# A change to a kernel

A Trainium2 kernel in raw Bass. Each change is traced through the code before it is run; then its result is given, and at the end why.

## The inputs

From the reference program:

~~~python
D_MODEL = 1024
BATCH = 1
SEQ = 256
DEPTH = 2
HEAD_DIM = 64
H_SB = 4
H_DSA = 4
H_IDX = 4
D_IDX = 64
TOPK_MAX = 256
H_SW = 8
KV_SW = 2
WINDOW = 128
BLOCK = 128
N_BRANCH = 3
N_BUCKETS = 32
MAX_DISTANCE = 128
N_MEM = 256
H_X = 4
XHEAD_DIM = 128
D_FF_DENSE = (11 * D_MODEL) // 4
N_EXPERTS = 8
TOP_K_EXPERTS = 2
D_FF_EXPERT = (7 * D_MODEL) // 2
N_DENSE_LAYERS = (DEPTH + 1) // 2
N_MOE_LAYERS = DEPTH // 2
EPS = 1e-6
IN_SIZES = (
    H_SB * HEAD_DIM, H_SB * HEAD_DIM, H_SB * HEAD_DIM,
    H_DSA * HEAD_DIM, HEAD_DIM, HEAD_DIM,
    H_IDX * D_IDX, D_IDX, H_IDX,
    H_SW * HEAD_DIM, KV_SW * HEAD_DIM, KV_SW * HEAD_DIM,
    N_BRANCH * D_MODEL,
)
N_IN = sum(IN_SIZES)
kernel_name = 'hybrid_gated_sb_dsa_swa_moe'
_drawn_inputs = setup_inputs
def setup_inputs(seed: int = 0) -> dict:
    key = jax.random.key(seed)
    ks = iter(jax.random.split(key, 32))
    D = D_MODEL
    def nrm(shape, scale):
        return jax.random.normal(next(ks), shape, jnp.float32) * scale
    def gain(shape):
        return 1.0 + nrm(shape, 0.02)
    w_a = H_SB * HEAD_DIM
    w_b = H_DSA * HEAD_DIM
    w_c = H_SW * HEAD_DIM
    w_x = H_X * XHEAD_DIM
    return {
        'x': nrm((BATCH, SEQ, D), 1.0),
        'mem': nrm((BATCH, N_MEM, D), 1.0),
        'rel_bias': nrm((N_BUCKETS, H_DSA + H_SW), 0.2),
        'norm_mix': gain((DEPTH, D)),
        'w_in': nrm((DEPTH, D, N_IN), D ** -0.5),
        'b_gate': nrm((DEPTH, N_BRANCH, D), 0.02),
        'qn_dsa': gain((DEPTH, HEAD_DIM)),
        'kn_dsa': gain((DEPTH, HEAD_DIM)),
        'qn_swa': gain((DEPTH, HEAD_DIM)),
        'kn_swa': gain((DEPTH, HEAD_DIM)),
        'sinks': nrm((DEPTH, H_SW), 0.5),
        'w_pa': nrm((DEPTH, w_a, D), w_a ** -0.5),
        'w_pb': nrm((DEPTH, w_b, D), w_b ** -0.5),
        'w_pc': nrm((DEPTH, w_c, D), w_c ** -0.5),
        'w_out': nrm((DEPTH, D, D), D ** -0.5),
        'norm_x': gain((DEPTH, D)),
        'norm_mem': gain((DEPTH, D)),
        'w_xq': nrm((DEPTH, D, w_x), D ** -0.5),
        'w_xkv': nrm((DEPTH, D, 2 * w_x), D ** -0.5),
        'w_xo': nrm((DEPTH, w_x, D), w_x ** -0.5),
        'qn_x': gain((DEPTH, XHEAD_DIM)),
        'kn_x': gain((DEPTH, XHEAD_DIM)),
        'norm_ffn': gain((DEPTH, D)),
        'w_gu_dense': nrm((N_DENSE_LAYERS, D, 2 * D_FF_DENSE), D ** -0.5),
        'w_down_dense': nrm((N_DENSE_LAYERS, D_FF_DENSE, D), D_FF_DENSE ** -0.5),
        'w_router': nrm((N_MOE_LAYERS, D, N_EXPERTS), D ** -0.5),
        'w_gu_moe': nrm((N_MOE_LAYERS, N_EXPERTS, D, 2 * D_FF_EXPERT), D ** -0.5),
        'w_down_moe': nrm((N_MOE_LAYERS, N_EXPERTS, D_FF_EXPERT, D), D_FF_EXPERT ** -0.5),
    }
def setup_inputs(seed=0):
    import zlib
    import numpy as np
    out = dict(_drawn_inputs(seed))
    spreads = {}
    factors = {'b_gate': 2.764,
     'qn_dsa': 3.494,
     'kn_dsa': 2.748,
     'qn_swa': 8.0,
     'kn_swa': 8.0,
     'sinks': 16.479,
     'norm_x': 2.776,
     'qn_x': 3.154,
     'kn_x': 8.0}
    for name, (base, spread) in spreads.items():
        noise = np.random.default_rng([zlib.crc32(name.encode()), seed]).standard_normal(out[name].shape)
        drawn = base * np.exp(spread * noise) if base else spread * noise
        out[name] = __import__('jax').numpy.asarray(drawn.astype(out[name].dtype))
    for name, factor in factors.items():
        out[name] = (out[name] * factor).astype(out[name].dtype)
    return out
~~~

## The kernel

This version passes the check below. Parts that the changes do not touch are left out, as marked.

~~~python
import math
from contextlib import ExitStack
import concourse.bass as bass
from concourse import mybir
F32 = mybir.dt.float32
F32R = mybir.dt.float32r
I32 = mybir.dt.int32
U32 = mybir.dt.uint32
ALU = mybir.AluOpType
ACT = mybir.ActivationFunctionType
AX = mybir.AxisListType
P = 128
# ... lines 13 to 17 left out
SLOT = 2048
RING = 3
FC = 256
NB = 512
# ... lines 22 to 24 left out
COL = dict(qb=0, kb=256, qc=320, kc=832, qa=960, ka=1216, qi=1472, ki=1728, wi=1792, vb=1796, va=1860, vc=2116, g=2244)
# ... lines 26 to 37 left out
def build(nc, t, out):
    L = t["gate_bias"].shape[0]
    S, D = t["x"].shape[1:]
    TT = S // P
    KC = D // P
    F_DENSE = t["dense_tiles"].shape[0] // (3 * P) * FC
    N_EXP = t["w_router"].shape[2]
    F_MOE = t["moe_tiles"].shape[0] // (3 * P * N_EXP) * FC
    H = 12
    N_DENSE, N_MOE = F_DENSE // FC, F_MOE // FC
# ... lines 48 to 50 left out
    FFN0 = {}
# ... lines 52 to 60 left out
        FFN0[l] = len(plan)
# ... lines 62 to 69 left out
    def low_done(s):
        return ("lo_done", s + 1)
# ... lines 72 to 92 left out
    with ctx:
        def sb(name, shape, dt=F32):
            return ctx.enter_context(nc.sbuf_tensor(name, shape, dt))
        sems = {}
        def sem(name):
            if name not in sems:
                sems[name] = ctx.enter_context(nc.semaphore(name))
            return sems[name]
# ... lines 101 to 103 left out
        x_sb = sb("x_sb", [P, TT, D])
        z = sb("z", [P, TT, N_IN])
        scratch = sb("scratch", [P, 6144])
        hT_hi = sb("hT_hi", [P, KC, S], F32R)
        hT_lo = sb("hT_lo", [P, KC, S], F32R)
# ... lines 109 to 117 left out
        w_router = sb("w_router", [P, KC, N_EXP])
# ... lines 119 to 123 left out
        ident, after_tri, ones, before_tri, iota, causal_add = (consts[:, i, :] for i in range(6))
        ps = ctx.enter_context(nc.psum_tensor("ps", [P, 8, NB], F32))
        psf = ps[:, :, :].rearrange("p b n -> p (b n)")
        expert_rows = nc.dram_tensor("rows_of_experts", ((2 * N_EXP + 1) * P, D), F32, kind="Internal").ap()
        sc = scratch[:, :]
        xn = sc[:, 0:2048].rearrange("p (t d) -> p t d", t=TT)
        hTf = sc[:, 2048:4096].rearrange("p (k s) -> p k s", k=KC)
        mem_n = mem_kv
# ... lines 132 to 137 left out
        ss, var, rstd, tmp = st[:, 0:32], st[:, 32:64], st[:, 64:96], st[:, 96:128]
        mx, negm, rsum = st[:, 128:140], st[:, 140:152], st[:, 152:164]
        s8 = st[:, 164:176]
        norm_rs = st[:, 176:184]
        top_s8 = st[:, 184:192]
        half = st[:, 192:224]
        warm = st[:, 224:225]
# ... lines 145 to 161 left out
        MOE, MOE0 = 3 * N_MOE, FFN0[L - 1]
# ... lines 163 to 236 left out
        def clear_rows(pool, l):
            pool.memset(z[:, 0, 0:D], 0.0).then_inc(sem("z_zero"), 1)
            pool.wait_ge(sem("z_zero"), 1)
            pool.dma_start(expert_rows.rearrange("(b p) d -> p b d", p=P),
                           z[:, 0:1, 0:D].to_broadcast([P, 2 * N_EXP + 1, D])).then_inc(sem("rows_put"), 16)
        def load_rows(pool, block):
# ... lines 243 to 253 stand in the diff
                                        None).then_inc(sem("rows_out"), 16)
# ... lines 255 to 257 left out
            with pool.Fori(1, n_it) as m:
                pool.wait_ge(sem("rows_T"), m)
# ... lines 260 to 262 left out
            pool.wait_ge(sem("rows_T"), n_it)
# ... lines 264 to 293 left out
            pool.wait_ge(sem("mm_done"), 2)
# ... lines 295 to 305 left out
                    pool.wait_ge(sem("xo_T"), 2 * l)
# ... lines 307 to 319 left out
                act.wait_ge(sem("mm_done"), free_v)
# ... lines 321 to 325 left out
        def act_split_to(act, cnt, end):
            while cnt.n < end:
                s = cnt.n
                _, kcs, n = plan[s]
                act_split(act, place[s], kcs * n, full[s], s - RING + 1 if s >= RING else None)
                cnt.n += 1
        def dve_split_to(v, cnt, end):
            while cnt.n < end:
                s = cnt.n
                _, kcs, n = plan[s]
                dve_split(v, place[s], kcs * n, s + 1)
                cnt.n += 1
        def slots_of(name, l):
            nblk = dict(order)[name]
            k2 = 2 if name in ("in", "xkv", "gate", "out", "xq") else 1
            return blocks[name, l], nblk, k2
# ... lines 342 to 346 left out
        def dve_rsqrt(v, name, width, dst=None):
            c = rs_cols(name)
            v.drain()
            v.tensor_scalar(var[:, c], ss[:, c], 1.0 / width, EPS, ALU.mult, ALU.add)
            v.drain()
            v.tensor_scalar(tmp[:, c].bitcast(I32), var[:, c].bitcast(I32), 1, None, ALU.logical_shift_right)
            v.tensor_scalar(half[:, c], var[:, c], -0.5, None, ALU.mult)
            v.tensor_scalar(var[:, c], var[:, c], math.sqrt(0.375), None, ALU.mult)
            v.drain()
            v.tensor_scalar(rstd[:, c].bitcast(I32), tmp[:, c].bitcast(I32), -1, 0x5f3759df, ALU.mult, ALU.add)
            v.drain()
            v.tensor_tensor(tmp[:, c], rstd[:, c], rstd[:, c], ALU.mult)
            v.drain()
            v.tensor_tensor(tmp[:, c], tmp[:, c], var[:, c], ALU.mult)
            v.drain()
            v.scalar_tensor_tensor(tmp[:, c], tmp[:, c], 1.25 / math.sqrt(0.375), tmp[:, c], ALU.subtract, ALU.mult)
            v.drain()
            v.scalar_tensor_tensor(rstd[:, c], tmp[:, c], 1.875, rstd[:, c], ALU.add, ALU.mult)
            v.drain()
            v.tensor_tensor(tmp[:, c], rstd[:, c], rstd[:, c], ALU.mult)
            v.drain()
# ... lines 368 to 373 stand in the diff
            act.activation(tmp[:, c], var[:, c], ACT.Ln)
            act.drain()
            act.activation(rstd[:, c], tmp[:, c], ACT.Exp, scale=-0.5).then_inc(sem("heads_rs0"), 1)
        def dve_heads_newton(v, l):
# ... lines 378 to 380 left out
            v.drain()
# ... lines 382 to 391 stand in the diff
                by, count = evacs[blk][i]
# ... lines 393 to 401 left out
        def halves(nchunk=KC):
            return [(i, slice(i * nchunk // 2, (i + 1) * nchunk // 2)) for i in range(2)]
        psT = psf[:, 0:KC * S].rearrange("p (k s) -> p k s", k=KC)
        GAIN = {"mix": 0, "mem": 1, "x": 2, "ffn": 3}
        def gain_of(name, l, k):
            g = (GAIN[name] * L + l) * KC + k
            return gains[:, g:g + 1]
        psTT = [psf[:, at:at + KC * P].rearrange("p (k s) -> p k s", k=KC) for at in (0, 6 * NB)]
        def pe_turn_tile(pe, l, i):
            for b in range(2):
                by, count = evacs[blk0["xo", l] + b][i]
                pe.wait_ge(sem(by), count)
            for k in range(KC):
                ins = pe.transpose(psTT[i][:, k, :], x_sb[:, i, k * P:(k + 1) * P], ident)
            ins.then_inc(sem("ffn_T"), 1)
# ... lines 417 to 426 left out
                    ins = v.scalar_tensor_tensor(hT_lo[:, k, i * P:(i + 1) * P], psTT[i][:, k, :], gain_of("ffn", l, k),
                                                 hT_hi[:, k, i * P:(i + 1) * P].bitcast(F32), ALU.mult, ALU.subtract)
                ins.then_inc(sem("ffn_L"), 1)
        def act_hi_gain(act, name, l, dst, part=(0, 1)):
# ... lines 431 to 434 left out
                ins.then_inc(sem(name + "_H"), 1)
        def dve_lo_gain(v, name, l, hi, dst, part=(0, 1)):
            for i, ks in [halves()[h] for h in part]:
                v.wait_ge(sem(name + "_H"), 2 * l + i + 1)
                for k in range(ks.start, ks.stop):
                    ins = v.scalar_tensor_tensor(dst[:, k, :], turned(name, k), gain_of(name, l, k), hi[:, k, :].bitcast(F32),
                                                 ALU.mult, ALU.subtract)
                ins.then_inc(sem(name + "_L"), 1)
        def act_hi(act, name, l, src, ready, nchunk=KC, mm=None, dst=hT_hi):
            for i, ks in halves(nchunk):
                if mm is not None:
# ... lines 446 to 463 stand in the diff
                ins = pe.matmul(acc, hi[:, k, cols], wl, start=False, stop=stop and j == len(hk) - 1)
            return ins
        def pe_block_slot(pe, s, k0, first, final, blk, x_lo=None, hi=hT_hi, lo=hT_lo, between=None):
# ... lines 467 to 470 left out
            for i in range(TT):
# ... lines 472 to 474 left out
                ins = pe_products(pe, ps[:, LIN + i, 0:n], [(k0 + k, cols) for k in range(kcs)],
                                  [(wh[:, k, :], wl[:, k, :]) for k in range(kcs)], first, final, hi=hi, lo=lo,
                                  x_lo=x_lo if i == 0 else None, w_low=low_done(s) if i == 0 else None)
# ... lines 478 to 481 left out
            ins.then_inc(sem("mm_done"), 1)
        def pe_linear(pe, name, l, k0=0, h_ready=None, part=None, hi=hT_hi, lo=hT_lo, between=None):
# ... lines 484 to 488 left out
                    pe.wait_ge(sem(h_ready + "_H"), 2 * l + h + 1)
# ... lines 490 to 492 left out
        def dve_linear(v, cnt, name, l, take, limit, b0=0, b1=None):
# ... lines 494 to 499 left out
                take(b, 0).then_inc(sem("evac"), 1)
                ahead(dve_split_to, v, cnt, last, limit)
                v.wait_ge(sem("mm_done"), last + 1)
                take(b, 1).then_inc(sem("evac"), 1)
# ... lines 504 to 528 left out
                ins.then_inc(sem("mm_done"), 1)
# ... lines 530 to 541 left out
                            ins.then_inc(sem("mm_done"), 1)
# ... lines 543 to 563 left out
                ins.then_inc(sem("mm_done"), 1)
# ... lines 565 to 578 left out
                    ins.then_inc(sem("mm_done" if h else "down_half"), 1)
# ... lines 580 to 612 left out
                act.wait_ge(sem("mm_done"), c * 3 + (base + 1))
# ... lines 614 to 643 left out
        def pe_moe_down(pe, first, last, lo_v, aT_v, ring=None):
# ... lines 645 to 655 left out
            ins.then_inc(sem("mm_done"), 1)
        def pe_moe_gate_up(pe, par, k, ring, bank, lo_v, x_lo=None):
            pe.wait_ge(sem("hi_done"), lo_v)
            wh = w_hi[:, ring, :].rearrange("p (k n) -> p k n", k=4)
            wl = w_lo[:, ring, :].rearrange("p (k n) -> p k n", k=4)
            pe_products(pe, ps[:, bank, :], [(4 * k + q, col_of(par)) for q in range(4)],
                        [(wh[:, q, :], wl[:, q, :]) for q in range(4)], k == 0, k == 1, x_lo=x_lo, w_low=("lo_done", lo_v)) \
                .then_inc(sem("mm_done"), 1)
        def pe_moe_chunk(pe, ip, par, u, d, x_lo=None):
# ... lines 665 to 675 left out
        def pe_turn_rows(pe, n):
            pe.wait_ge(sem("xg_in"), n * 16)
            for k in range(KC):
                ins = pe.transpose(psG[:, k, :], xg_sb[:, k * P:(k + 1) * P], ident)
# ... lines 680 to 690 stand in the diff
            pe_turn_rows(pe, n + 1)
# ... lines 692 to 694 left out
                pe_moe_chunk(pe, ip, par, u, 1)
# ... lines 696 to 707 stand in the diff
            for i in range(TT):
                ins = pe.transpose(ps[:, 7, i * P:(i + 1) * P], last_hot[:, i, :], ident)
# ... lines 710 to 756 left out
        def act_moe_split(act, p, ring, full_v, free_v):
            act.wait_ge(sem(f"moe_full{p}"), full_v)
            act.wait_ge(sem("mm_done"), free_v)
            act.activation(w_hi[:, ring, :], moe_raw(p), ACT.Copy).then_inc(sem("hi_done"), 1)
        def act_silu(act, bank, mm_v):
            act.wait_ge(sem("mm_done"), mm_v)
            act.activation(silu_sb[:, 0, :], ps[:, bank, 0:FC], ACT.Silu).then_inc(sem("silu"), 1)
# ... lines 764 to 769 stand in the diff
        def act_y(act, mm_v):
            act.wait_ge(sem("mm_done"), mm_v)
            act.activation(y_sb, psf[:, 0:1024], ACT.Copy).then_inc(sem("y_sb"), 1)
        def act_expert(act, ip, par):
            off, coff, full, n = at(ip, par, MOE), at(ip, par, N_MOE), at(ip, par, MOE // 6 * 16), at(ip, par, 1)
            first = first_expert(ip, par)
# ... lines 776 to 782 left out
            def silu(u, d):
                skipped = first and isinstance(u, int) and 2 * u + d == 1
                act_silu(act, 5 - d, off + (u * 6 + (3 * d + MOE0 - 2 + skipped)))
            def aT(u, d):
# ... lines 787 to 793 stand in the diff
                    if isinstance(ip, int):
                        act.wait_ge(sem("last_T"), 1)
                        act.activation(last_to_token, ps[:, 7, 0:2 * P], ACT.Copy).then_inc(sem("last_to_token"), 1)
# ... lines 797 to 828 left out
        def dve_rows_lo(v, n, par):
            v.wait_ge(sem("hg_H"), n)
            v.tensor_tensor(hT_lo[:, :, col_of(par)], psG, hT_hi[:, :, col_of(par)].bitcast(F32), ALU.subtract) \
                .then_inc(sem("hg_L"), 1)
        def dve_expert(v, ip, par):
            off, coff, n = at(ip, par, MOE), at(ip, par, N_MOE), at(ip, par, 1)
            first = first_expert(ip, par)
# ... lines 836 to 840 left out
            def gated(u, d):
                dve_gated(v, 5 - d, coff + (u * 2 + (d + N_DENSE)))
            def aT(u, d):
# ... lines 844 to 850 stand in the diff
        def dve_moe(v):
# ... lines 852 to 862 left out
            for n in range(2 * TT):
                h, i = n // TT, n % TT
                dst = x_sb[:, i, h * NB:(h + 1) * NB]
# ... lines 866 to 875 left out
        IDX = {1: sc[:, 4608:5632].rearrange("p (h s) -> p h s", h=4),
# ... lines 877 to 899 left out
        xPT = sc[:, 2048:4096].rearrange("p (m h q) -> p m h q", m=2, h=4)
        psX = psf[:, 2048:4096].rearrange("p (g s) -> p g s", g=8)
        psXT = [psf[:, 1024 * i:1024 * i + 1024].rearrange("p (m h q) -> p m h q", m=2, h=4) for i in range(TT)]
# ... lines 903 to 905 left out
        gain_row = z_flat[:, 3 * SLOT + D:3 * SLOT + 2 * D]
# ... lines 907 to 911 left out
        psG = psf[:, 1024:2048].rearrange("p (k s) -> p k s", k=KC)
        rt = headsT[:, 8, 0:192]
        logits = rt[:, 0:16].rearrange("p (t e) -> p t e", t=TT)
# ... lines 915 to 1041 left out
        def pe_cross_keys(pe, l):
            pe.wait_ge(sem("k_normed"), l + 1)
            for h in range(4):
                for i in range(TT):
# ... lines 1046 to 1059 stand in the diff
                ins = pe.transpose(ps[:, i, h * P:(h + 1) * P], xq_n[:, i, h * P:(h + 1) * P], ident)
            ins.then_inc(sem("x_queries_T"), 1)
        def pe_queries(pe, l):
            s, blk = blocks["xq", l], blk0["xq", l]
            for i in range(TT):
                wait_evac(pe, blk - 1, i)
                for h in range(2):
                    x_lo = None
                    if i == 0:
                        pe.wait_ge(sem("x_H"), 2 * l + h + 1)
                        x_lo = ("x_L", 2 * l + h + 1)
                    ins = pe_tile_slot(pe, s + h, i, ps[:, LIN + i, :], 4 * h, h == 0, h == 1, x_lo, hi=o_hi, lo=o_lo)
                    if i == 1:
                        ins.then_inc(sem("mm_done"), 1)
# ... lines 1074 to 1088 left out
            ins.then_inc(sem("x_probs_T"), 1)
        def pe_cross_out(pe, l, i, heads):
            for h in heads:
                for m in range(2):
                    ins = pe.matmul(psXO[:, i, h, :], xv_n[:, m, h * P:(h + 1) * P],
                                    xPT[:, m, h, i * P:(i + 1) * P], start=m == 0, stop=m == 1)
            return ins
        def pe_cross(pe, l):
            pe.wait_ge(sem("x_kT"), l + 1)
            pe_cross_scores(pe, l, 0)
            pe_query_T(pe, l, 1)
# ... lines 1100 to 1119 stand in the diff
        def pe_idle_products(pe, n):
            for _ in range(n):
                pe.matmul(ps[:, 7, :], ident, x_sb[:, 0, 0:NB], start=True, stop=True)
        def pe_program(pe):
            pe.wait_ge(sem("ident_in"), 16)
            for l in range(L):
# ... lines 1126 to 1130 left out
                        pe.wait_ge(sem("ffn_added"), l)
                    else:
                        pe.wait_ge(sem("x1_in"), 16)
# ... lines 1134 to 1168 left out
                def turn_next():
                    pe.wait_ge(sem("ffn_half"), l + 1)
# ... lines 1171 to 1186 stand in the diff
            pe.matmul(ps[:, 6, 8:16], before_tri, chosen[:, 1, :], start=False, stop=True).then_inc(sem("ranks"), 1)
# ... lines 1188 to 1190 left out
        def act_memory(act, l, b, i):
            if i == 0:
                act.wait_ge(sem("tile0_done"), blk0["xkv", l] + b + 1)
            else:
                act.wait_ge(sem("mm_done"), blocks["xkv", l] + 2 * b + 2)
            act.activation(mem_kv[:, b, i * NB:(i + 1) * NB], ps[:, LIN + i, :], ACT.Copy,
                           scale=norm_rs[:, 2 + i:3 + i]).then_inc(sem("act_evac"), 1)
        def end_of(name, l):
            s, nblk, per = slots_of(name, l)
# ... lines 1200 to 1278 left out
        def act_cross(act, cnt, l):
            s, blk = blocks["xq", l], blk0["xq", l]
            for i in range(TT):
                wait_evac(act, blk, i)
                for h in range(4):
                    ins = act.activation(sc[:, 5120 + h * P:5120 + (h + 1) * P], xq_n[:, i, h * P:(h + 1) * P], ACT.Square,
                                         accum_out=ss[:, 4 * i + h:4 * i + h + 1])
# ... lines 1286 to 1292 left out
            for g in range(8):
                if g % 4 == 0:
                    act.wait_ge(sem("x_max"), 2 * l + g // 4 + 1)
                ins = act.activation(xP[:, g, :], psX[:, g, :], ACT.Exp, bias=negm[:, g:g + 1], scale=rstd[:, g:g + 1],
# ... lines 1297 to 1302 stand in the diff
            act.activation(xPT[:, 0, :, P:S], psXT[1][:, 0, :, :], ACT.Copy).then_inc(sem("x_pT_act"), 1)
            for i in range(TT):
                act.wait_ge(sem("xo_T"), 2 * l + i + 1)
                c = slice(i * P, (i + 1) * P)
                act.activation(hT_hi[:, 0:4, c], psXO[:, i, :, :], ACT.Copy).then_inc(sem("xo_H"), 1)
        def act_program(act):
            cnt = Count()
            act.dma_start(gains[:, :], t["gain_tiles"]).then_inc(sem("gains"), 16)
            for l in range(L):
# ... lines 1312 to 1324 stand in the diff
                    .then_inc(sem("head_squares"), 1)
                act_split_to(act, cnt, s0 + 7)
# ... lines 1327 to 1344 left out
                if l < L - 1:
                    for i in range(TT):
                        act_ffn_hi(act, l, i)
                        act.activation(sc[:, 1024 * i:1024 * i + 1024], x_sb[:, i, :], ACT.Square, accum_out=ss[:, i:i + 1]) \
                            .then_inc(sem("ffn_squares"), 1)
                    act.wait_ge(sem("ffn_rs"), l + 1)
                else:
# ... lines 1352 to 1364 stand in the diff
            act_moe(act)
        def dve_topk_start(v, tt):
            acc = IDX[tt][:, 0, :]
# ... lines 1368 to 1377 left out
        def dve_topk_rounds(v, tt, n):
            acc = IDX[tt][:, 0, :]
            for _ in range(n):
                v.max(top_s8, acc)
                v.drain()
                v.match_replace(acc, top_s8, acc, TAKEN)
                v.drain()
# ... lines 1385 to 1390 left out
        def dve_gate(v, l, j, i):
            n, c0 = min(NB, N_IN - G0 - j * NB), G0 + j * NB
            bias_row = z[:, 1, c0:c0 + n]
            if i == 0:
                v.wait_ge(sem("tile0_done"), blk0["gate", l] + j + 1)
            else:
                v.wait_ge(sem("mm_done"), gate0[l] + min(2 * j + 2, N_GATE))
            v.scalar_tensor_tensor(z[:, i, c0:c0 + n], ps[:, LIN + i, 0:n], norm_rs[:, i:i + 1], bias_row,
                                   ALU.mult, ALU.add).then_inc(sem("evac"), 1)
            if i and j in (2, 4, 5):
                v.drain().then_inc(sem("z_done"), 1)
# ... lines 1402 to 1427 left out
        def dve_mixers(v, cnt, l):
# ... lines 1429 to 1452 left out
            v.tensor_tensor(T2, psf[:, 0:3 * NB], T2, ALU.add).then_inc(sem("a_logs"), 1)
# ... lines 1454 to 1456 left out
            for d in diag(T1, 0):
# ... lines 1458 to 1475 stand in the diff
            v.wait_ge(sem("probs_T1"), l + 1)
            v.tensor_copy(PT[:, 1, :, :], psPT[:, 1, :, :]).then_inc(sem("pT1_sb"), 1)
            dve_split_to(v, cnt, g0 + 8)
# ... lines 1479 to 1505 left out
        def dve_row_max(v, l, tt, between=None):
# ... lines 1507 to 1524 left out
        def dve_out_lo(v, l, n, tt):
# ... lines 1526 to 1531 stand in the diff
                for b in range(nblk):
                    end = COL["g"] + j * D + (b + 1) * NB
                    v.wait_ge(sem("gates"), 3 * l + (1 if end <= GATE_AT[1] else 2 if end <= GATE_AT[2] else 3))
# ... lines 1535 to 1541 stand in the diff
                            v.wait_ge(sem("mm_done"), last + 1)
                        g = gates[:, i, j * D + b * NB:j * D + (b + 1) * NB]
                        m = xn[:, i, b * NB:(b + 1) * NB]
                        prod = sc[:, 2048 + i * NB:2048 + (i + 1) * NB]
                        v.tensor_tensor(prod if j else m, ps[:, LIN + i, :], g, ALU.mult).then_inc(sem("evac"), 1)
                        v.drain()
                        if j:
                            ins = v.tensor_tensor(m, m, prod, ALU.add)
                    if j == 2:
# ... lines 1551 to 1557 stand in the diff
            dve_rsqrt(v, "xk", P)
# ... lines 1559 to 1583 left out
        def dve_cross(v, cnt, l):
# ... lines 1585 to 1589 left out
                    v.wait_ge(sem("mm_done"), s + 2)
                v.tensor_scalar(xq_n[:, i, :], ps[:, LIN + i, :], norm_rs[:, 4 + i:5 + i], None, ALU.mult) \
                    .then_inc(sem("evac"), 1)
# ... lines 1593 to 1598 left out
            dve_rsqrt(v, "xq1", P)
            v.drain()
            dve_cross_max(v, l, 1)
# ... lines 1602 to 1608 stand in the diff
            for i in range(TT):
                v.wait_ge(sem("xo_H"), 2 * l + i + 1)
                c = slice(i * P, (i + 1) * P)
                v.tensor_tensor(hT_lo[:, 0:4, c], psXO[:, i, :, :], hT_hi[:, 0:4, c].bitcast(F32), ALU.subtract) \
                    .then_inc(sem("xo_L"), 1)
                if i == 0:
                    dve_split_to(v, cnt, s + 4)
        def dve_xo(v, cnt, l, limit):
            s, blk = blocks["xo", l], blk0["xo", l]
            for i in range(TT):
                for b in range(2):
                    if i == 0:
                        v.wait_ge(sem("tile0_done"), blk + b + 1)
                    else:
                        v.wait_ge(sem("mm_done"), s + b + 1)
                    dst = x_sb[:, i, b * NB:(b + 1) * NB]
                    v.tensor_tensor(dst, xo_acc(b, i), dst, ALU.add).then_inc(sem("evac"), 1)
                    if i == 1 and b == 0 and l < L - 1:
                        dve_split_to(v, cnt, min(s + 3, limit))
# ... lines 1628 to 1633 stand in the diff
                v.drain()
                v.max(top8[:, i, :], logits[:, i, :])
# ... lines 1636 to 1639 left out
                v.drain()
# ... lines 1641 to 1655 stand in the diff
            v.drain()
            v.tensor_reduce(rank, prod, AX.X, ALU.add)
# ... lines 1658 to 1681 left out
        def dve_last(v):
# ... lines 1683 to 1700 left out
            v.tensor_tensor(g_last, g, in_last, ALU.mult)
# ... lines 1702 to 1707 stand in the diff
                lim = FFN0[l]
                s0 = blocks["in", l]
# ... lines 1710 to 1730 stand in the diff
                    v.wait_ge(sem("router_in"), 16)
                    v.tensor_tensor(w_router[:, :, :], w_router[:, :, :],
                                    bc(gains[:, g0:g0 + KC].unsqueeze(2), [P, KC, N_EXP]), ALU.mult) \
                        .then_inc(sem("w_router_g"), 1)
# ... lines 1735 to 1741 left out
                dve_linear(v, cnt, "in", l, take_in(v), s0 + 12, b0=GB0 - 1, b1=GB0)
# ... lines 1743 to 1750 stand in the diff
                dve_linear(v, cnt, "out", l, add_to_x(v), lim, b0=1)
                dve_lo_gain(v, "x", l, o_hi, o_lo)
# ... lines 1753 to 1757 left out
                if l < L - 1:
                    dve_ffn_lo(v, l, 1)
                    v.wait_ge(sem("ffn_squares"), 2)
                    dve_rsqrt(v, "ffn", D, norm_rs[:, 6:8]).then_inc(sem("ffn_rs"), 1)
                    v.drain()
# ... lines 1763 to 1778 stand in the diff
# ... lines 1779 to 1803 left out
    for _, source, first, k, n in LINEARS:
# ... lines 1805 to 1811 left out
    E, D, F2 = w_gu.shape
# ... lines 1813 to 1854 left out
    shape = inputs["x"].shape
# ... lines 1856 to 1859 left out
~~~

## The check

Each version is built for the chip and then run in the instruction-level simulator with its race detector on. The run must end, and the outputs must be finite and agree with the reference within bounds. A version can fail by a data race, a semaphore race, a deadlock, NaN or inf, wrong values, a read of memory that it has not written, or a refusal by the build. The simulator fills memory that was never written with NaN and refuses most reads of bytes that still belong to an earlier tile.

## Change 1, to the kernel above

~~~diff
--- before.py
+++ after.py
@@ -243,11 +243,12 @@
             pool.dma_start(xg_sb, expert_rows[bass.ds(block * P, P), :]).then_inc(sem("xg_in"), 16)
         def pool_moe(pool):
             pool.wait_ge(sem("gain_row"), 16)
-            pool.wait_ge(sem("xn_scaled0"), 1)
-            pool.tensor_tensor(xn[:, 0, :], xn[:, 0, :], gain_row, ALU.mult).then_inc(sem("xn_row0"), 1)
+            pool.wait_ge(sem("xn_scaled"), 2)
+            pool.wait_ge(sem("rows_T"), 1)
+            for i in range(TT):
+                pool.tensor_tensor(xn[:, i, :], xn[:, i, :], gain_row, ALU.mult).then_inc(sem("xn_rows"), 1)
             pool.wait_ge(sem("rows_put"), 16)
-            pool.wait_ge(sem("xn_row0"), 1)
-            pool.wait_ge(sem("xn_row1"), 1)
+            pool.wait_ge(sem("xn_rows"), 2)
             pool.wait_ge(sem("row_no"), 1)
             for k in range(2 * TT):
                 pool.indirect_dma_start(expert_rows, bass.IndirectOffsetOnAxis(row_no[:, k:k + 1], 0), xn[:, k % TT, :],
@@ -368,6 +369,11 @@
             v.tensor_tensor(tmp[:, c], tmp[:, c], half[:, c], ALU.mult)
             v.drain()
             return v.scalar_tensor_tensor(rstd[:, c] if dst is None else dst, tmp[:, c], 1.5, rstd[:, c], ALU.add, ALU.mult)
+        def act_squares(act, src, col, name):
+            for i in range(TT):
+                act.activation(sc[:, 1024 * i:1024 * i + 1024], src[:, i, :], ACT.Square,
+                               accum_out=ss[:, col + i:col + i + 1]).then_inc(sem(name), 1)
+            act.drain()
         def act_heads_rsqrt(act, l):
             c = rs_cols("heads")
             act.wait_ge(sem("heads_var"), l + 1)
@@ -382,10 +388,6 @@
             v.scalar_tensor_tensor(tmp[:, c], tmp[:, c], -0.5, var[:, c], ALU.mult, ALU.mult)
             v.drain()
             v.scalar_tensor_tensor(rstd[:, c], tmp[:, c], 1.5, rstd[:, c], ALU.add, ALU.mult)
-            v.drain()
-        def dve_sumsq(v, src, i, col):
-            v.tensor_tensor_reduce(sc[:, 0:1024], src[:, i, :], src[:, i, :], 1.0, 0.0, ALU.mult, ALU.add,
-                                   ss[:, col + i:col + i + 1])
             v.drain()
         def wait_evac(pe, blk, i):
             if blk >= 0:
@@ -446,18 +448,20 @@
                     act.wait_ge(sem("mm_done"), mm)
                 act.wait_ge(sem(ready), 2 * l + i + 1)
                 act.activation(dst[:, ks, :], src[:, ks, :], ACT.Copy).then_inc(sem(name + "_H"), 1)
-        def dve_lo(v, name, l, src, nchunk=KC):
-            for i, ks in halves(nchunk):
+        def dve_lo(v, name, l, src, nchunk=KC, part=(0, 1)):
+            for i, ks in [halves(nchunk)[h] for h in part]:
                 v.wait_ge(sem(name + "_H"), 2 * l + i + 1)
                 v.tensor_tensor(hT_lo[:, ks, :], src[:, ks, :], hT_hi[:, ks, :].bitcast(F32), ALU.subtract) \
                     .then_inc(sem(name + "_L"), 1)
-        def pe_products(pe, acc, hk, wk, start, stop, hi=hT_hi, lo=hT_lo, x_lo=None, w_low=None):
+        def pe_products(pe, acc, hk, wk, start, stop, hi=hT_hi, lo=hT_lo, x_lo=None, w_low=None, between=None):
             for j, ((k, cols), (wh, _)) in enumerate(zip(hk, wk)):
                 pe.matmul(acc, hi[:, k, cols], wh, start=start and j == 0, stop=False)
             if x_lo is not None:
                 pe.wait_ge(sem(x_lo[0]), x_lo[1])
             for (k, cols), (wh, _) in zip(hk, wk):
                 pe.matmul(acc, lo[:, k, cols], wh, start=False, stop=False)
+            if between is not None:
+                between(pe, 0)
             if w_low is not None:
                 pe.wait_ge(sem(w_low[0]), w_low[1])
             for j, ((k, cols), (_, wl)) in enumerate(zip(hk, wk)):
@@ -680,11 +684,12 @@
             ins.then_inc(sem("rows_T"), 1)
         def pe_expert(pe, ip, par):
             n = at(ip, par, 1)
-            pe.wait_ge(sem("hg_H"), n + 1)
             if first_expert(ip, par):
-                for k in range(2):
-                    pe_moe_gate_up(pe, par, k, (MOE0 + k) % RING, 4, MOE0 + k + 1, ("hg_L", 1) if k == 0 else None)
+                for k, half in enumerate(("first", "hg")):
+                    pe.wait_ge(sem(half + "_H"), 1)
+                    pe_moe_gate_up(pe, par, k, (MOE0 + k) % RING, 4, MOE0 + k + 1, (half + "_L", 1))
             else:
+                pe.wait_ge(sem("hg_H"), n + 1)
                 pe_moe_chunk(pe, ip, par, 0, 0, ("hg_L", n + 1))
             pe_moe_chunk(pe, ip, par, 0, 1)
             pe_moe_chunk(pe, ip, par, 1, 0)
@@ -696,12 +701,13 @@
         def pe_moe(pe):
             pe_idle_products(pe, 2)
             pe.wait_ge(sem("first_hot"), 1)
-            pe.wait_ge(sem("xn_row0"), 1)
-            pe.wait_ge(sem("xn_row1"), 1)
+            pe.wait_ge(sem("xn_scaled"), 2)
             for k in range(KC):
                 for i in range(TT):
                     ins = pe.matmul(psG[:, k, :], xn[:, i, k * P:(k + 1) * P], first_hot[:, i, :],
                                     start=i == 0, stop=i == TT - 1)
+                if k == KC // 2 - 1:
+                    ins.then_inc(sem("first_T"), 1)
             ins.then_inc(sem("rows_T"), 1)
             pe_expert(pe, 0, 0)
             pe.wait_ge(sem("last_hot"), 1)
@@ -764,6 +770,19 @@
         def act_aT(act, n):
             act.wait_ge(sem("aT_turned"), n)
             act.activation(aT_hi[:, :, 0:P], psA(1), ACT.Copy).then_inc(sem("aT_hi"), 1)
+        def act_first_rows_hi(act):
+            for (i, ks), (ready, done) in zip(halves(), (("first_T", "first_H"), ("rows_T", "hg_H"))):
+                act.wait_ge(sem(ready), 1)
+                for k in range(ks.start, ks.stop):
+                    ins = act.activation(hT_hi[:, k, 0:P], psG[:, k, :], ACT.Copy, scale=gain_of("ffn", L - 1, k))
+                ins.then_inc(sem(done), 1)
+        def dve_first_rows_lo(v):
+            for (i, ks), (ready, done) in zip(halves(), (("first_H", "first_L"), ("hg_H", "hg_L"))):
+                v.wait_ge(sem(ready), 1)
+                for k in range(ks.start, ks.stop):
+                    ins = v.scalar_tensor_tensor(hT_lo[:, k, 0:P], psG[:, k, :], gain_of("ffn", L - 1, k),
+                                                 hT_hi[:, k, 0:P].bitcast(F32), ALU.mult, ALU.subtract)
+                ins.then_inc(sem(done), 1)
         def act_rows_hi(act, n, par):
             act.wait_ge(sem("rows_T"), n)
             act.activation(hT_hi[:, :, col_of(par)], psG, ACT.Copy).then_inc(sem("hg_H"), 1)
@@ -787,7 +806,7 @@
                 act_aT(act, coff + (u * 2 + (d + N_DENSE)))
             def hook(what):
                 if what == "first rows":
-                    act_rows_hi(act, 1, 0)
+                    act_first_rows_hi(act)
                     act.wait_ge(sem("top_two"), 1)
                     act.activation(g2[:, 0:2], g2[:, 0:2], ACT.Exp).then_inc(sem("gate_exp"), 1)
                 elif what == "y":
@@ -844,7 +863,7 @@
                 dve_aT(v, coff + (u * 2 + (d + N_DENSE)))
             def hook(what):
                 if what == "first rows":
-                    dve_rows_lo(v, 1, 0)
+                    dve_first_rows_lo(v)
                 elif what == "rows":
                     dve_rows_lo(v, n + 2, 1 - par)
             moe_order(split, gated, aT, hook, first, v.Fori)
@@ -1046,14 +1065,14 @@
                     c = (8 + h) * S + i * P
                     ins = pe.transpose(psf[:, c:c + P], xk_n[:, i, h * P:(h + 1) * P], ident)
             ins.then_inc(sem("x_keys_T"), 1)
-        def pe_tile_slot(pe, s, i, acc, k0, first, final, x_lo=None, hi=hT_hi, lo=hT_lo):
+        def pe_tile_slot(pe, s, i, acc, k0, first, final, x_lo=None, hi=hT_hi, lo=hT_lo, between=None):
             ring, (_, kcs, n) = place[s], plan[s]
             cols = slice(i * P, (i + 1) * P)
             pe.wait_ge(sem("hi_done"), s + 1)
             wh = w_hi[:, ring, 0:kcs * n].rearrange("p (k n) -> p k n", k=kcs)
             wl = w_lo[:, ring, 0:kcs * n].rearrange("p (k n) -> p k n", k=kcs)
             return pe_products(pe, acc, [(k0 + k, cols) for k in range(kcs)], [(wh[:, k, :], wl[:, k, :]) for k in range(kcs)],
-                               first, final, hi=hi, lo=lo, x_lo=x_lo, w_low=low_done(s) if i == 0 else None)
+                               first, final, hi=hi, lo=lo, x_lo=x_lo, w_low=low_done(s) if i == 0 else None, between=between)
         def pe_query_T(pe, l, i):
             wait_evac(pe, blk0["xq", l], i)
             for h in range(4):
@@ -1100,20 +1119,28 @@
             pe_cross_scores(pe, l, 1)
             pe_cross_probs_T(pe, l, 0)
             pe.wait_ge(sem("x_pT_dve"), 2 * l + 1)
-            pe_cross_out(pe, l, 0, (0, 1))
+            pe.wait_ge(sem("x_pT_act"), 2 * l + 1)
+            pe_cross_out(pe, l, 0, (0, 1, 2, 3)).then_inc(sem("xo_T"), 1)
             pe_cross_probs_T(pe, l, 1)
-            pe_cross_out(pe, l, 0, (2, 3)).then_inc(sem("xo_T"), 1)
             pe.wait_ge(sem("x_pT_dve"), 2 * l + 2)
-            pe.wait_ge(sem("x_pT_act"), l + 1)
+            pe.wait_ge(sem("x_pT_act"), 2 * l + 2)
             pe_cross_out(pe, l, 1, (0, 1, 2, 3)).then_inc(sem("xo_T"), 1)
         def xo_acc(b, i):
             return ps[:, (2 if b else LIN) + i, :]
+        def pe_logits(pe, i):
+            pe.wait_ge(sem("w_router_g"), 1)
+            pe.wait_ge(sem("xT_sb"), i + 1)
+            for k in range(KC):
+                ins = pe.matmul(ps[:, 4 + i, 0:8], hTf[:, k, i * P:(i + 1) * P], w_router[:, k, :],
+                                start=k == 0, stop=k == KC - 1)
+            ins.then_inc(sem("logits"), 1)
         def pe_xo(pe, l):
             s = blocks["xo", l]
             for i in range(TT):
                 pe.wait_ge(sem("xo_H"), 2 * l + i + 1)
                 for b in range(2):
-                    pe_tile_slot(pe, s + b, i, xo_acc(b, i), 0, True, True, ("xo_L", 2 * l + i + 1) if b == 0 else None) \
+                    pe_tile_slot(pe, s + b, i, xo_acc(b, i), 0, True, True, ("xo_L", 2 * l + i + 1) if b == 0 else None,
+                                 between=pe_logits if l == L - 1 and i and b else None) \
                         .then_inc(sem("mm_done" if i else "tile0_done"), 1)
                     if i == 1 and b == 0:
                         pe_turn_tile(pe, l, 0)
@@ -1171,16 +1198,9 @@
                     pe_turn_half(pe, "mix", x_sb, 0)
                 if l == 0:
                     pe_dense(pe, FFN0[0], N_DENSE, turn_next)
-            pe.wait_ge(sem("w_router_g"), 1)
-            for i in range(TT):
-                pe.wait_ge(sem("xT_sb"), i + 1)
-                for k in range(KC):
-                    ins = pe.matmul(ps[:, 4 + i, 0:8], hTf[:, k, i * P:(i + 1) * P], w_router[:, k, :],
-                                    start=k == 0, stop=k == KC - 1)
-                ins.then_inc(sem("logits"), 1)
-                if i == 0:
-                    pe_turn_tile(pe, L - 1, 1)
-            pe_idle_products(pe, 3)
+            pe_turn_tile(pe, L - 1, 1)
+            pe_logits(pe, 1)
+            pe_idle_products(pe, 2)
             pe.wait_ge(sem("chosen"), 1)
             pe.matmul(ps[:, 6, 0:8], before_tri, chosen[:, 0, :], start=True, stop=True)
             pe.matmul(ps[:, 6, 8:16], ones, chosen[:, 0, :], start=True, stop=False)
@@ -1297,6 +1317,8 @@
                                      accum_out=rsum[:, g:g + 1])
                 if g % 4 == 3:
                     ins.then_inc(sem("x_exps"), 1)
+            act.wait_ge(sem("x_probs_T"), 2 * l + 1)
+            act.activation(xPT[:, 0, :, 0:P], psXT[0][:, 0, :, :], ACT.Copy).then_inc(sem("x_pT_act"), 1)
             act.activation(warm, ident[:, 0:1], ACT.Silu)
             act_split_to(act, cnt, s + 4)
             act.wait_ge(sem("x_probs_T"), 2 * l + 2)
@@ -1312,13 +1334,22 @@
                 lim = FFN0[l]
                 s0 = blocks["in", l]
                 if l == 0:
+                    act.wait_ge(sem("ident_in"), 16)
+                    act.activation(warm, ident[:, 0:1], ACT.Copy)
                     act.wait_ge(sem("gains"), 16)
                     act_hi_gain(act, "mix", l, hT_hi, part=(0,))
                     act_split_to(act, cnt, s0 + 1)
+                    act.wait_ge(sem("x1_in"), 16)
+                    act_squares(act, x_sb, 0, "mix_squares")
                     act_hi_gain(act, "mix", l, hT_hi, part=(1,))
                 else:
                     act_split_to(act, cnt, s0 + 2)
                     act_hi_gain(act, "mix", l, hT_hi)
+                    act_squares(act, x_sb, 0, "mix_squares")
+                act_split_to(act, cnt, s0 + 5)
+                if l == 0:
+                    act.wait_ge(sem("mem0_in"), 16)
+                    act_squares(act, mem_n, 30, "mem_squares")
                 act_split_to(act, cnt, s0 + 6)
                 wait_evac(act, blk0["in", l] + 1, 1)
                 act.activation(squares.rearrange("p (t d) -> p t d", t=TT), z[:, :, 0:NORMED], ACT.Square) \
@@ -1352,13 +1383,13 @@
                     for i in range(TT):
                         act.wait_ge(sem("ffn_T"), 2 * l + i + 1)
                         act.activation(hTf[:, :, i * P:(i + 1) * P], psTT[i], ACT.Copy).then_inc(sem("xT_sb"), 1)
-                        act.activation(sc[:, 4096:5120], x_sb[:, i, :], ACT.Square, accum_out=ss[:, i:i + 1]) \
-                            .then_inc(sem("ffn_squares"), 1)
-                        act.drain()
+                        if i == 0:
+                            act.activation(sc[:, 4096:5120], x_sb[:, i, :], ACT.Square, accum_out=ss[:, i:i + 1]) \
+                                .then_inc(sem("ffn_squares"), 1)
                     act.wait_ge(sem("ffn_rs"), l + 1)
-                    for i in (1, 0):
+                    for i in range(TT):
                         act.activation(xn[:, i, :], x_sb[:, i, :], ACT.Copy, scale=norm_rs[:, 6 + i:7 + i]) \
-                            .then_inc(sem(f"xn_scaled{i}"), 1)
+                            .then_inc(sem("xn_scaled"), 1)
                 if l == 0:
                     act_dense(act, FFN0[0], N_DENSE)
                     cnt.n = FFN0[0] + 3 * N_DENSE
@@ -1458,18 +1489,19 @@
                 ins = v.tensor_tensor(d, d, tri, ALU.mult)
             ins.then_inc(sem("a_att"), 1)
             dve_split_to(v, cnt, g0 + 2)
-            dve_topk_rounds(v, 0, 4)
             v.wait_ge(sem("oT_H"), 3 * l + 1)
             v.tensor_tensor(o_lo[:, 0:2, :], ps[:, 5, :].rearrange("p (c s) -> p c s", c=2),
                             o_hi[:, 0:2, :].bitcast(F32), ALU.subtract).then_inc(sem("oT_L"), 1)
+            dve_topk_rounds(v, 0, 4)
             dve_split_to(v, cnt, g0 + 3)
             dve_masked(v, l, 0, 1)
             dve_gate(v, l, 0, 0)
             dve_row_max(v, l, 1, between=0)
             dve_split_to(v, cnt, g0 + 5)
-            dve_topk_rounds(v, 0, 4)
+            dve_topk_rounds(v, 0, 1)
+            dve_gate(v, l, 1, 0)
+            dve_topk_rounds(v, 0, 3)
             dve_topk_end(v, 0)
-            dve_gate(v, l, 1, 0)
             dve_gate(v, l, 1, 1)
             dve_probs(v, l, 0, 1)
             dve_split_to(v, cnt, g0 + 7)
@@ -1526,6 +1558,9 @@
             v.wait_ge(sem("oT_H"), 3 * l + n + 2)
             q = slice(tt * P, (tt + 1) * P)
             v.tensor_tensor(o_lo[:, 2:8, q], psO, o_hi[:, 2:8, q].bitcast(F32), ALU.subtract).then_inc(sem("oT_L"), 1)
+        def lim_pc(l):
+            s, nblk, per = slots_of("pc", l)
+            return s + nblk * per - 1 + RING
         def dve_merge(v, cnt, l, lim):
             for j, name in enumerate(("pa", "pb", "pc")):
                 s, nblk, per = slots_of(name, l)
@@ -1535,7 +1570,8 @@
                     last = s + (b + 1) * per - 1
                     blk = blk0[name, l] + b
                     for i in range(TT):
-                        dve_split_to(v, cnt, min(last + RING - 1 + i, lim))
+                        if not (j == 2 and b == 1 and i == 1):
+                            dve_split_to(v, cnt, min(last + RING - 1 + i, lim))
                         if i == 0:
                             v.wait_ge(sem("tile0_done"), blk + 1)
                         else:
@@ -1551,7 +1587,7 @@
                         ins.then_inc(sem(("merged_half", "merged")[b]), 1)
         def dve_cross_keys_ss(v):
             v.drain()
-            sq = sc[:, 0:1024]
+            sq = sc[:, 4096:5120]
             v.tensor_tensor(sq.rearrange("p (t d) -> p t d", t=TT), xk_n, xk_n, ALU.mult)
             v.drain()
             v.tensor_reduce(ss[:, 0:8], sq.rearrange("p (h d) -> p h d", d=P), AX.X, ALU.add)
@@ -1602,7 +1638,7 @@
             dve_cross_probs(v, l, 0)
             dve_split_to(v, cnt, s + 3)
             v.wait_ge(sem("x_probs_T"), 2 * l + 1)
-            v.tensor_copy(xPT[:, :, :, 0:P], psXT[0]).then_inc(sem("x_pT_dve"), 1)
+            v.tensor_copy(xPT[:, 1, :, 0:P], psXT[0][:, 1, :, :]).then_inc(sem("x_pT_dve"), 1)
             dve_cross_probs(v, l, 1)
             v.wait_ge(sem("x_probs_T"), 2 * l + 2)
             v.tensor_copy(xPT[:, 1, :, P:S], psXT[1][:, 1, :, :]).then_inc(sem("x_pT_dve"), 1)
@@ -1628,6 +1664,8 @@
                         dve_ffn_lo(v, l, 0)
             dve_split_to(v, cnt, limit)
         def dve_router(v):
+            v.wait_ge(sem("ffn_squares"), 2 * L - 1)
+            v.tensor_tensor_reduce(sc[:, 4096:5120], x_sb[:, 1, :], x_sb[:, 1, :], 1.0, 0.0, ALU.mult, ALU.add, ss[:, 1:2])
             for i in range(TT):
                 v.wait_ge(sem("logits"), i + 1)
                 v.tensor_copy(logits[:, i, :], ps[:, 4 + i, 0:8])
@@ -1641,15 +1679,11 @@
                 for j in range(2):
                     v.tensor_scalar(oh[:, j, i, :], iota[:, 0:8], topi[:, i, j:j + 1], None, ALU.is_equal)
                 if i == 0:
-                    v.wait_ge(sem("ffn_squares"), 2 * L)
                     dve_rsqrt(v, "ffn", D, norm_rs[:, 6:8]).then_inc(sem("ffn_rs"), 1)
             v.drain()
             v.tensor_tensor(chosen, oh[:, 0], oh[:, 1], ALU.add).then_inc(sem("chosen"), 1)
             for i in range(TT):
                 v.tensor_tensor(g2[:, i:i + 1], top8[:, i, 1:2], top8[:, i, 0:1], ALU.subtract)
-            v.wait_ge(sem("gain_row"), 16)
-            v.wait_ge(sem("xn_scaled1"), 1)
-            v.tensor_tensor(xn[:, 1, :], xn[:, 1, :], gain_row, ALU.mult).then_inc(sem("xn_row1"), 1)
             v.wait_ge(sem("ranks"), 1)
             ranks = ps[:, 6, 0:16].rearrange("p (t e) -> p t e", t=TT).unsqueeze(1)
             v.tensor_tensor(prod, oh, bc(ranks, [P, 2, TT, N_EXP]), ALU.mult)
@@ -1702,6 +1736,11 @@
             v.drain()
             v.tensor_tensor(g_other, g, g_last, ALU.subtract).then_inc(sem("g_split"), 1)
             v.tensor_tensor(slot, g_last[:, 0, :], g_last[:, 1, :], ALU.add)
+        def dve_add_half(v, h):
+            for i in range(TT):
+                dst = x_sb[:, i, h * NB:(h + 1) * NB]
+                ins = v.tensor_tensor(dst, ps[:, 2 * i + h, :], dst, ALU.add)
+            return ins
         def dve_program(v):
             cnt = Count()
             for l in range(L):
@@ -1710,21 +1749,26 @@
                 if l == 0:
                     v.wait_ge(sem("gains"), 16)
                 dve_lo_gain(v, "mix", l, hT_hi, hT_lo, part=(0,))
-                dve_split_to(v, cnt, s0 + 1)
-                dve_lo_gain(v, "mix", l, hT_hi, hT_lo, part=(1,))
-                dve_split_to(v, cnt, s0 + 2)
-                for i in range(TT):
-                    dve_sumsq(v, x_sb, i, 0)
-                dve_rsqrt(v, "mix", D, norm_rs[:, 0:2])
-                dve_split_to(v, cnt, s0 + RING)
+                if l == 0:
+                    dve_split_to(v, cnt, s0 + 1)
+                    v.wait_ge(sem("mix_squares"), 2)
+                    dve_rsqrt(v, "mix", D, norm_rs[:, 0:2])
+                    dve_lo_gain(v, "mix", l, hT_hi, hT_lo, part=(1,))
+                    dve_split_to(v, cnt, s0 + 2)
+                else:
+                    v.wait_ge(sem("mm_done"), s0)
+                    dve_add_half(v, 1).then_inc(sem("ffn_added"), 1)
+                    dve_split_to(v, cnt, s0 + 2)
+                    dve_lo_gain(v, "mix", l, hT_hi, hT_lo, part=(1,))
+                    v.wait_ge(sem("mix_squares"), 2 * l + 2)
+                    dve_rsqrt(v, "mix", D, norm_rs[:, 0:2])
                 v.drain()
                 if l == L - 1:
                     v.wait_ge(sem("rows_put"), 16)
                 dve_linear(v, cnt, "in", l, take_in(v), gate0[l], b1=1)
                 if l == 0:
                     v.wait_ge(sem("mem0_in"), 16)
-                    for i in range(TT):
-                        dve_sumsq(v, mem_n, i, 30)
+                    v.wait_ge(sem("mem_squares"), 2)
                     dve_rsqrt(v, "mem", D, norm_rs[:, 2:4])
                 else:
                     g0 = (GAIN["ffn"] * L + L - 1) * KC
@@ -1743,8 +1787,10 @@
                 dve_split_to(v, cnt, s0 + 12)
                 dve_mixers(v, cnt, l)
                 dve_merge(v, cnt, l, lim)
-                dve_lo(v, "mrg", l, psT)
+                dve_lo(v, "mrg", l, psT, part=(0,))
+                dve_split_to(v, cnt, lim_pc(l))
                 dve_cross_keys_ss(v)
+                dve_lo(v, "mrg", l, psT, part=(1,))
                 dve_split_to(v, cnt, blocks["out", l] + RING)
                 dve_linear(v, cnt, "out", l, add_to_x(v), lim, b1=1)
                 dve_cross_keys(v, l)
@@ -1763,16 +1809,9 @@
                 if l == 0:
                     dve_dense(v, FFN0[0], N_DENSE)
                     cnt.n = FFN0[0] + 3 * N_DENSE
-                    dve_split_to(v, cnt, cnt.n + 2)
-                    for h in range(2):
-                        if h == 0:
-                            v.wait_ge(sem("down_half"), 1)
-                        else:
-                            v.wait_ge(sem("mm_done"), FFN0[0] + 3 * N_DENSE)
-                        for i in range(TT):
-                            dst = x_sb[:, i, h * NB:(h + 1) * NB]
-                            ins = v.tensor_tensor(dst, ps[:, 2 * i + h, :], dst, ALU.add)
-                        ins.then_inc(sem("ffn_added" if h else "ffn_half"), 1)
+                    v.wait_ge(sem("down_half"), 1)
+                    dve_add_half(v, 0).then_inc(sem("ffn_half"), 1)
+                    dve_split_to(v, cnt, cnt.n + 1)
             dve_router(v)
             dve_moe(v)
         block = ctx.enter_context(nc.Block())
~~~

### Trace

1. Hunks, in order.
   - pool_moe: waits `xn_scaled` 2 and `rows_T` 1, scales both xn tiles, `xn_rows`.
   - `act_squares` added, `dve_sumsq` removed: sc[0:2048], ss columns 0:2 and 30:32.
   - `dve_lo` gains `part`; `pe_products` and `pe_tile_slot` gain `between`.
   - pe_expert and pe_moe: `first_T`, `first_H`, `first_L`; psG in banks 2 and 3.
   - First-row helpers on ACT and DVE apply `gain_of`.
   - Cross attention: the xPT copy of tile 0 is split between ACT and DVE; `x_pT_act` counts twice a layer.
   - `pe_logits(0)` moves inside pe_xo (bank 4); `pe_logits(1)` follows the turn of tile 1.
   - act_program: warm-up, `mix_squares`, `mem_squares`; one `ffn_squares` in the last layer.
   - Mixers: top-k rounds, o_lo and gate reordered. Merge: one split moved. Key squares move to sc[4096:5120].
   - dve_router: squares of x_sb tile 1 on DVE. `dve_add_half` splits the dense add across the layer boundary.

2. Does the pool scale xn while PE still reads it? PE's `rows_T` increment is on the last one-hot matmul, and PE completes matmuls in order. The pool waits `rows_T` 1 before its in-place multiply, and later waits `xn_rows` 2 before its scatter. ACT raises `xn_scaled` to 2 before PE reads either tile. Closed.

3. First rows. `psG = psf[:, 1024:2048]` puts k = 0..3 in bank 2 and k = 4..7 in bank 3. At k = 3 `first_T` fires; ACT reads bank 2 while PE writes bank 3. ACT then reads bank 3 after `rows_T`, while DVE reads bank 2 after `first_H`. DVE reads bank 3 only after `hg_H`. No bank is shared at one time. The gate/up product for k = 0 uses chunks 0..3 with `first_H`/`first_L`; k = 1 uses 4..7 with `hg_H`/`hg_L`. Each of `hg_H` and `hg_L` still rises once for expert 0. The gain is applied once, to the transposed rows here and to xn by the pool for the scatter. Closed.

4. Cross probabilities. psXT[0] spans banks 0 and 1; m = 0 is bank 0 (ACT), m = 1 bank 1 (DVE). In layer 0 PE waits `x_pT_act` 1 then 2, in layer 1 3 then 4; ACT increments in that order. ACT's exps need `x_max` 2l+2, which DVE raises in `dve_cross_max(v, l, 1)` before `dve_cross_probs(v, l, 0)`. No cycle.

5. Layer boundary, l = 1. Can DVE waiting for `mix_H` 3 block the add that PE needs? After `dve_add_half(v, 0)` raises `ffn_half`, PE turns half 0 and ACT raises `mix_H` to 3 before waiting for half 1. DVE then does the half-1 add from banks 1 and 3 and raises `ffn_added`; PE turns half 1; ACT raises `mix_H` 4, then `mix_squares` 4. DVE waits exactly 2*1+2 = 4. The old wait was FFN0[0] + 3*N_DENSE and the new one is s0, the next slot number after the dense ones by `cnt.n`. The cycle does not exist.

6. Scratch of `act_squares`. In layer 0 DVE waits `mix_squares` 2 and `mem_squares` 2 before its later scratch work; the two ACT passes over sc[0:2048] are parted by `act.drain()`. For mem, ACT's prior `act_split_to(act, cnt, s0 + 5)` needs slot 4, thus mm_done 2, which block 0 gives with the lo slots 0 and 1 already split. DVE reaches the mem wait only after block 0. Closed. In layer 1 the x_sb read follows PE's turn of both halves, hence both adds.

7. `pe_logits(0)` inside tile 1, block 1 of pe_xo: it waits `xT_sb` 1, which needs `ffn_T` 3, raised by `pe_turn_tile(pe, l, 0)` just after block 0. The open group sits in bank 2 + 1 = 3 and the logits in bank 4, so its start clears nothing of that group. The turn of tile 0 waited for both tile-0 evacuations. `pe_logits(1)` follows `pe_turn_tile(1)`, which waits for tile 1's. Closed. LIN is left out.

8. Mixers: 4 + 1 + 3 rounds equal the old 4 + 4, and gate (1,0) still comes before (1,1), so the evac order holds. In merge the skipped split (last + RING) is done by `lim_pc`: s + nblk*per - 1 + 3, the same end. Other users of sc[4096:5120] at the key squares are left out.

9. dve_router counts: layer 0 raises `ffn_squares` by 2, the last layer by 1, total 3; `2 * L - 1` = 3. ACT's write to sc[4096:5120] is therefore finished before DVE's. ss[:, 0:1] is ACT's and ss[:, 1:2] DVE's; `dve_rsqrt` begins with `v.drain()`. These are in order.

10. Is x_sb[:, 1, :] finished when DVE reads it? The writer is dve_xo: `v.tensor_tensor(dst, xo_acc(b, i), dst, ALU.add).then_inc(sem("evac"), 1)`, whose last trip is i = 1, b = 1, writing x_sb[:, 1, 512:1024]. For l = L-1 the `l < L - 1` bodies are skipped. `dve_split_to(v, cnt, limit)` follows; dve_cross already split to s + 4 (two xq slots, two xo slots), the end before FFN0, so it emits nothing. Next comes `v.wait_ge(sem("ffn_squares"), 2 * L - 1)` and then `v.tensor_tensor_reduce(sc[:, 4096:5120], x_sb[:, 1, :], x_sb[:, 1, :], ...)`.

11. Could that wait order the add transitively? `ffn_squares` 3 comes from ACT after `ffn_T` 3, which PE raises for tile 0 and which waits only for evacs of tile 0. The adds of tile 1 wait on mm_done s+1 and s+2; the second is raised after that turn. So `ffn_squares` may already be 3 when the last add is issued, and implies nothing about it.

12. Does one engine's queue order suffice? The Trainium skill's page "VectorE: DVE Perf Modes" says a same-engine read-after-write with no semaphore between two consecutive DVE ops can read stale data, the writer's last columns included. The kernel acts on that rule: `dve_rsqrt` drains between every dependent pair, and the removed `dve_sumsq` drained after each reduction. The old router read x_sb nowhere on DVE; ACT did, behind `ffn_T`, which waits for the adds. The replacement keeps no such link. Lines 1753 to 1757, which hold the calls after `dve_lo_gain(v, "x", ...)`, are left out; a drain there after dve_xo would close it, but none is printed.

13. Weighing. The semaphore counts, banks and gain move close. The one open access is DVE's new read of x_sb tile 1 straight behind its own add, with no drain or covering semaphore, on every schedule. A race detector would meet it in the last layer before any output. The forecast is a data race on x_sb, with the omitted lines as the remaining doubt.

Verdict before the run: it fails with a data race (chance of passing: 30 in 100).

### Result

The version failed with a data race.

~~~text
RaceCondition: Single-core race (core 0)
READ(x_sb) without proper synchronization with prior op WRITE(x_sb) which is DVE instruction #708, but this READ is only synchronized with DVE instructions through #707.
Prior Instruction I-3197 : DVE TensorTensor wait:S[mm_done]>=110 out=[dt.float32@x_sb_set+1024:[[2048, 128], [1, 512]]] in=[dt.float32@ps_set+3584:[[4096, 128], [1, 512]], dt.float32@x_sb_set+1024:[[2048, 128], [1, 512]]] op=AluOpType.add  update:S[evac]++1
Current Instruction I-3201 : DVE TENSOR_TENSOR_REDUCE wait:S[ffn_squares]>=3 out=[dt.float32@scratch_set+4096:[[6144, 128], [1, 1024]], dt.float32@st_set+1:[[225, 128], [1, 1]]] in=[dt.float32@x_sb_set+1024:[[2048, 128], [1, 1024]], dt.float32@x_sb_set+1024:[[2048, 128], [1, 1024]], 0, 1] isa_opcode=174 verify=True op_name=TENSOR_TENSOR_REDUCE rd1_en=True subdim=0 shape=CustomDveShape.TTSS imm2=0.0 row=1 perf_max=0 stateful=False 
~~~

## Trying a fix

Steps 10 to 12 found this fault: DVE instruction #708, I-3197, is the last add of `dve_xo` into x_sb at +1024, and I-3201 is the new `v.tensor_tensor_reduce` of `dve_router`, ordered only through #707. A `v.drain()` before the read supplies the missing order.

~~~diff
--- before.py
+++ after.py
@@ -1666,4 +1666,5 @@
         def dve_router(v):
             v.wait_ge(sem("ffn_squares"), 2 * L - 1)
+            v.drain()
             v.tensor_tensor_reduce(sc[:, 4096:5120], x_sb[:, 1, :], x_sb[:, 1, :], 1.0, 0.0, ALU.mult, ALU.add, ss[:, 1:2])
             for i in range(TT):
~~~

The drain stands between I-3197 and I-3201 on the same queue, so the add has completed before the squares are read. It waits on no other engine and changes no semaphore count, so it brings no cycle. The write to sc[4096:5120] stays behind `ffn_squares` 3, and `dve_rsqrt` drains before it reads ss. What remains is a second fault behind this one, in the expert or scatter code that runs later and is partly left out. Chance of passing: 77 in 100.

The patched version passed the check.

The pass confirms that the drain orders tile 1's adds before the new read; the patched version was not run on a chip. It cures the fault and keeps the squares of tile 1 on DVE. The try's "is the last add of `dve_xo`" is false: offset +1024 with 512 columns is i = 1, b = 0, and the last add is i = 1, b = 1.

## Why change 1 failed

The deciding rule is that DVE queue order does not complete a write before the next read; it stands in the message and in the Trainium skill's VectorE page.

Before the change ACT squared tile 1 after `ffn_T`, whose turn waits for tile 1's evacuations.

Harm on a chip is unclear. That page measured stale reads for a tail copy and a [P,1] operand, and one intervening DVE op removes them.

The trace in hindsight. The forecast of a data race on x_sb was right. Steps 11 and 12 decided it, and both hold. Step 10 singled out the last trip, i = 1, b = 1; the message names the other half, b = 0. Step 11's ground, that the turn waits only for evacuations of tile 0, covers both halves. Step 10's claim that the split "emits nothing" and step 12's lack of a drain rested on left-out lines; the result settles the second. The patched version keeps the rest of the change, so the doubts left on LIN and on other users of sc[4096:5120] caused no failure in the simulator.

To carry over. When an operation moves from one engine to the engine that wrote its input, check that a drain or a semaphore covering every part of that input replaces the cross-engine wait; a semaphore raised for an earlier tile does not.
